# A change to a kernel

A Trainium2 kernel in raw Bass. Each change is traced through the code before it is run; then its result is given, and at the end why.

## The inputs

From the reference program:

~~~python
D_MODEL = 1024
BATCH = 1
SEQ = 512
DEPTH = 1
MLA_HEADS = 8
MLA_NOPE = 64
MLA_ROPE = 32
MLA_V = 64
MLA_Q_LORA = 512
MLA_KV_LORA = 256
DIL_HEADS = 8
DIL_HEAD_DIM = 64
DIL_PATTERNS = ((128, 1), (512, 4), (2048, 16))
DIL_WIDTH = DIL_HEADS * DIL_HEAD_DIM
MIX_WIDTH = MLA_HEADS * MLA_V + DIL_WIDTH
IN_COLS = MLA_Q_LORA + MLA_KV_LORA + MLA_ROPE + 3 * DIL_WIDTH
SPLITS = (MLA_Q_LORA,
          MLA_Q_LORA + MLA_KV_LORA,
          MLA_Q_LORA + MLA_KV_LORA + MLA_ROPE,
          MLA_Q_LORA + MLA_KV_LORA + MLA_ROPE + DIL_WIDTH,
          MLA_Q_LORA + MLA_KV_LORA + MLA_ROPE + 2 * DIL_WIDTH)
D_FF = 2816
CONV_WIDTH = 3
ROPE_THETA = 10000.0
EPS = 1e-6
Q_BLOCK = 128
NEG_INF = -1e30
DEPTH_2 = 2
MIX_WIDTH_2 = D_MODEL
DA_WIDTH = MIX_WIDTH_2 // 2
SC_WIDTH = MIX_WIDTH_2 // 4
LRU_WIDTH = MIX_WIDTH_2 - DA_WIDTH - SC_WIDTH
DA_HEAD_DIM = 64
DA_HEADS = DA_WIDTH // (2 * DA_HEAD_DIM)
NUM_BUCKETS = 32
MAX_DISTANCE = 128
SUBLN_EPS = 1e-5
SC_KERNEL = 3
def setup_inputs(seed=0):
    out = dict(first_inputs(seed))
    for name, value in second_inputs(seed + 1).items():
        if name != "x":
            out[name + "_2"] = value
    return out
def setup_inputs(seed=0):
    import zlib
    import numpy as np
    out = dict(_drawn_inputs(seed))
    spreads = {}
    factors = {'g_mix_norm': 5.883,
     'g_q_lat': 8.0,
     'g_kv_lat': 3.434,
     'g_mla_q_nope': 8.0,
     'g_mla_q_pe': 8.0,
     'g_mla_k_nope': 8.0,
     'g_mla_k_pe': 8.0,
     'g_dil_q': 8.0,
     'g_dil_k': 8.0,
     'b_conv': 4.054,
     'ffn1_norm_2': 4.244,
     'lam_k1_2': 5.199,
     'lam_k2_2': 8.0,
     'subln_gain_2': 20.081,
     'lru_conv_b_2': 113.392,
     'lru_ba_2': 200.0,
     'lru_bx_2': 200.0,
     'ffn2_norm_2': 6.284,
     'final_norm_2': 20.871,
     'lru_wa_2': 28.008,
     'lru_lambda_2': 25.312,
     'lru_conv_w_2': 8.0,
     'lru_wx_2': 8.0}
    for name, (base, spread) in spreads.items():
        noise = np.random.default_rng([zlib.crc32(name.encode()), seed]).standard_normal(out[name].shape)
        drawn = base * np.exp(spread * noise) if base else spread * noise
        out[name] = __import__('jax').numpy.asarray(drawn.astype(out[name].dtype))
    for name, factor in factors.items():
        out[name] = (out[name] * factor).astype(out[name].dtype)
    return out
~~~

## The kernel

This version passes the check below. Parts that the changes do not touch are left out, as marked.

~~~python
from contextlib import ExitStack
import math
import numpy as np
import concourse.bass as bass
from concourse import mybir
from concourse.alu_op_type import AluOpType as ALU
ACT = mybir.ActivationFunctionType
F32 = mybir.dt.float32
F32R = mybir.dt.float32r
I32 = mybir.dt.int32
P = 128
S = 512
D = 1024
DT = D // P
# ... lines 15 to 42 left out
UNIT = {name: n for n, name in enumerate(UNITS)}
# ... lines 44 to 56 left out
AT = {name: v for v, name in enumerate(STREAM)}
# ... lines 58 to 67 left out
STORED = {name: v for v, name in enumerate(stored_order())}
U_ALL = len(STORED)
def column_plan():
    at, n = {}, 0
# ... lines 72 to 74 left out
        at[name] = n
# ... lines 76 to 78 left out
    at, n = {}, 0
# ... lines 80 to 82 left out
        at[name] = n
# ... lines 84 to 87 left out
CONST = {name: n * P for n, name in enumerate(("ident", "ones", "perm64", "permq"))}
# ... lines 89 to 111 left out
    def inc(self, kind, *step, by=1):
        if kind not in self.sems:
            self.sems[kind] = self.ctx.enter_context(self.nc.semaphore("s_" + kind))
        self.count[kind] = self.count.get(kind, 0) + by
        if self.built:
            assert self.value[step] == (kind, self.count[kind]), (kind, step)
        else:
            assert step not in self.value, step
            self.value[step] = (kind, self.count[kind])
        return self.sems[kind], by
    def land(self, kind, *step):
        return self.inc(kind, *step, by=16)
    def at(self, *step):
        if not self.built:
            return None, 0
        kind, v = self.value[step]
        return self.sems[kind], v
# ... lines 129 to 133 left out
def build(nc, wstream, ada_in, x_in, pos_in, cols_in, layer_in, const_in, strip_in, bucket_in, rel_in, lru_in, y_out):
    scratch = nc.dram_tensor("bias_by_distance", (8, 640), F32, kind="Internal").ap()
    strips_dram = nc.dram_tensor("bias_strips", (8, P, S), F32, kind="Internal").ap()
    with ExitStack() as ctx:
        sig = Signals(nc, ctx)
        inc, land, at = sig.inc, sig.land, sig.at
        top = [-(-nc.sbuf_base // 64) * 64]
        def place(name, shape, dt=F32, where=None):
            if where is None:
                where = top[0]
                top[0] += -(-int(np.prod(shape[1:])) * 4 // 32) * 32
                assert top[0] <= nc.sbuf_usable_end, name
            return nc.alloc_sbuf_tensor_at(name, shape, dt, offset=where)
        raw = [place(f"raw{s}", [P, UB, P]) for s in range(2)]
        whi = [place(f"whi{s}", [P, UB, P], F32R) for s in range(2)]
        wlo = [place(f"wlo{s}", [P, UB, P], F32R) for s in range(2)]
        x = place("x", [P, DT, S])
        ahi = place("ahi", [P, DT, S], F32R)
        alo = place("alo", [P, DT, S], F32R)
        big = top[0]
        hhi = place("hhi", [P, FT, S], F32R)
        hlo = place("hlo", [P, FT, S], F32R)
        def region(name, tile, shape, dt=F32):
            return place(name, shape, dt, big + int(tile * TILE))
        const = place("const", [P, len(CONST) * P])
        cols = place("cols", [P, NCOL])
        lc = [place(f"lc{l}", [P, NLCOL]) for l in range(LAYERS)]
        bd = [place(f"bd{l}", [P, 4, P]) for l in range(LAYERS)]
        mod = place("mod", [P, 48])
# ... lines 163 to 172 stand in the diff
        stat = [place(f"stat{s}", [P, 16]) for s in range(4)]
        ps = ctx.enter_context(nc.psum_tensor("ps", [P, 8, S], F32))
        early = region("early", 0, [P, ADA_EARLY, UB, P])
        c32 = region("c32", 33.25, [P, DT, 32])
        part = [region(f"part{i}", 42 + 0.5 * i, [P, 2 * P]) for i in range(4)]
        lat_hi, lat_lo = region("lat_hi", 0, [P, 4, S], F32R), region("lat_lo", 4, [P, 4, S], F32R)
        zq, zk = region("zq", 0, [P, 4, S]), region("zk", 4, [P, 4, S])
        kpe = region("kpe", 8, [P, S])
        qn, qp, kn = region("qn", 17, [P, 4, S]), region("qp", 21, [P, 2, S]), region("kn", 4, [P, 4, S])
        qt, kt_ = region("qt", 9, [P, 8, S]), region("kt", 17, [P, 8, S])
        q_turned = region("q_turned", 35.5, [P, 2, S])
        mla_out = [(region(f"mla_hi{i}", 9 + 2 * i, [P, S], F32R), region(f"mla_lo{i}", 10 + 2 * i, [P, S], F32R)) for i in range(4)]
        vt, zv = region("vt", 25, [P, 4, S]), region("zv", 17, [P, 4, S])
        sin_dil, cos_dq, cos_dk = (region(name, 29 + n, [P, S]) for n, name in enumerate(("sin_dil", "cos_dq", "cos_dk")))
        strip_row = region("strip_row", 32, [P, S])
# ... lines 188 to 190 left out
        sin_mla, cos_q, cos_k = (region(name, 37 + n, [P, S]) for n, name in enumerate(("sin_mla", "cos_q", "cos_k")))
# ... lines 192 to 196 left out
        seed_of = {"q": region("seed_q", 40, [P, S]), "kv": rstd, "z": region("seed_z", 21, [P, S])}
        r_of = {"q": region("r_q", 40, [P, S], F32R), "kv": place("r_kv", [P, S], F32R, at_rstd), "z": region("r_z", 21, [P, S], F32R)}
# ... lines 199 to 238 left out
        def C(name, w=P):
            return const[:, CONST[name]:CONST[name] + w]
# ... lines 241 to 244 left out
        def bank(b, m=P, n=S, lo=0):
            return ps[lo:lo + m, b, 0:n]
# ... lines 247 to 291 left out
        def pe_program(pe):
            def mm3(out, s, b, m, rhi, rlo, start, stop, home=None):
                wh, wl = (w[:, b, 0:m] for w in home or (whi[s], wlo[s]))
                pe.matmul(out, wh, rhi, start=start, stop=False)
                pe.matmul(out, wl, rhi, start=False, stop=False)
                return pe.matmul(out, wh, rlo, start=False, stop=stop)
            def unit(u, banks, inputs, parts, order=range(DT), width=P):
                pe.wait_ge(*at("lo", u))
                for kt in order:
                    if inputs:
                        pe.wait_ge(*at(*inputs(kt)))
                    for m in range(2):
                        hi, lo = parts(kt)
                        ins = mm3(bank(banks[m]), u % 2, kt * 2 + m, P, hi, lo, kt == order[0], kt == order[-1], (hi_of(u), lo_of(u)))
                ins.then_inc(*inc("unit", "unit", u))
            def a_parts(kt):
# ... lines 308 to 313 stand in the diff
                pe.matmul(bank(6), C("ones"), rstd[:], start=True, stop=False)
                pe.wait_ge(*at("x_sq", key, DT - 1))
                pe.matmul(bank(6), C("ones"), sq[1][:], start=False, stop=True).then_inc(*inc("total", "total", key))
            def ada_rows(a):
                k = EARLY.index(a)
                pe.wait_ge(*at("early", a))
                if k >= 2:
                    pe.wait_ge(*at("ada_copy", EARLY[k - 2]))
                for kt in range(DT):
                    g = 32 * (kt % 4)
                    ins = pe.matmul(ps[g:g + 32, ROW_BANK[k % 2], 0:2 * P], c32[:, kt, :], early[:, a, 2 * kt:2 * kt + 2, :].rearrange("p b n -> p (b n)"),
                                    start=(kt < 4), stop=(kt >= 4))
                ins.then_inc(*inc("ada_rows", "ada_rows", a))
            def ada_columns(a):
                k = EARLY.index(a)
# ... lines 329 to 334 left out
            def warm(n):
                for _ in range(n):
                    pe.matmul(bank(7), C("ones"), x[:, 0, :], start=True, stop=True)
# ... lines 338 to 345 left out
            def ada_sums(a, b):
                pe.wait_ge(*at("ada_sum", a))
                for m in range(2):
                    ins = pe.transpose(ps[:, b, P * m:P * (m + 1)], acc(a)[:, P * m:P * (m + 1)], C("ident"))
# ... lines 350 to 353 left out
            pe.matmul(bank(1), C("ones")[0:1, :], tmp[1][0:1, :], start=True, stop=True).then_inc(*inc("pos", "pos"))
            ada_rows(4)
            pe.wait_ge(*at("x_added", DT - 1))
            total(3, "x")
# ... lines 358 to 382 left out
            for l in range(LAYERS):
                pe.wait_ge(*at("lam_products", l))
                ins = pe.matmul(ps[:, 1, 2 * l:2 * l + 2], C("ones")[0:64, :], lsmall[l][0:64, 0:2], start=True, stop=True)
# ... lines 386 to 400 left out
            pe.wait_ge(*at("rstd", "x"))
# ... lines 402 to 409 left out
            def product(t):
# ... lines 411 to 434 left out
                for n, (wh, wl, hi, lo) in enumerate(blocks):
# ... lines 436 to 481 left out
            def head_scores(h, *free):
# ... lines 483 to 488 left out
                if h > 0:
                    pe.wait_ge(*at("top", h - 1))
# ... lines 491 to 494 left out
            def pair_scores(p, step):
                if step == 0:
                    pe.wait_ge(*at("head", ("z", p - 4)))
                    pe.wait_ge(*at("head", ("z", p)))
                    pe.wait_ge(*(at("pair_top", p - 1, 1) if p > 4 else at("top", 7)))
# ... lines 500 to 506 left out
            def head_values(h, *free):
# ... lines 508 to 513 left out
                for j in range(4):
                    ins = pe.transpose(ps[:, 4, P * j:P * (j + 1)], src[:, P * j:P * (j + 1)], C("ident"))
                ins.then_inc(*inc("values", "values", h))
            def head_turn(h, banks):
                maps = E[h % 2] if h < 8 else E_pair[h // 2][h % 2]
                pe.wait_ge(*(at("exp", h) if h < 8 else at("norm", h)))
                for b in banks:
# ... lines 521 to 526 left out
                    for j in range(4):
                        if KAT[j][0] == b:
                            for i in range(j, 4):
                                src, to = QAT[i][2] + P * j, KAT[j][1] + P * (i - j)
                                ins = pe.transpose(ps[:, (3, 4, 3)[b], to:to + P], maps[:, src:src + P], C("ident"))
# ... lines 532 to 556 left out
            def pair_features(p):
                pe.wait_ge(*at("otok", p))
                for i in range(4):
                    ins = pe.transpose(ps[:, 5, P * i:P * (i + 1)], otok1[:, P * i:P * (i + 1)], C("ident"))
# ... lines 561 to 575 left out
            for n, t in enumerate(PROJECTED):
# ... lines 577 to 604 left out
            for h in range(8):
                z_half(h + 2, 0, 6, ("moved", ("z", h + 1 if h else 0)) if h < 7 else ("tile", ("z", 8)))
                if h == 0:
                    pe.wait_ge(*at("moved", ("z", 1)))
                    statistics(("z", 0), ("z", 1))
                    scale(("kn", 2), 0, ("top", 0))
# ... lines 611 to 722 left out
                pe.wait_ge(*at("sh_part"))
                pe.wait_ge(*at("x_wo", 5))
                for m in range(2):
                    ins = pe.matmul(ps[:, 4, m:m + 1], sh_part[:, P * m:P * m + P], ONE_32ND, start=True, stop=True)
                ins.then_inc(*inc("sh_mm", "sh_mm"))
            first_gate_unit()
            def feed_forward(f, a_key, before, root):
                for i in range(HALF):
                    g, v = UNIT["gate" + f, i], UNIT["up" + f, i]
                    if f == "c" and i == 1:
                        for m in range(2):
                            pe.wait_ge(*at("first_gate", m))
                    else:
                        for m in range(2):
                            pe.wait_ge(*(at("gate_out", f, i - 1, m) if i else at(*before[m])))
# ... lines 738 to 745 stand in the diff
                    if f == "c" and i in (2, 4, 6, 8):
                        ada_sums(19 + i // 2, 7)
                for c in range(4):
                    banks = (2 * (c % 2), 2 * (c % 2) + 1)
                    for m in range(2):
                        if c >= 2:
                            pe.wait_ge(*at("x_" + f, 2 * (c - 2) + m))
                        else:
                            pe.wait_ge(*at("gate_out" if c == 0 else "up_out", f, HALF - 1, m))
                    for part in range(3):
                        u = UNIT["down" + f, 3 * c + part]
                        n = min(8, FT - 8 * part)
                        pe.wait_ge(*at("lo", u))
                        if u == len(UNITS) - 1:
                            for m in range(2):
# ... lines 761 to 764 left out
                            continue
                        for kt in range(n):
                            t = 8 * part + kt
                            if c == 0:
                                pe.wait_ge(*at("hidden", f, t))
                            for m in range(2):
                                ins = mm3(bank(banks[m]), u % 2, kt * 2 + m, P, hhi[:, t, :], hlo[:, t, :], t == 0, t == FT - 1)
                        ins.then_inc(*inc("unit", "unit", u))
            feed_forward("c", "conv", [("x_wo", 0), ("x_wo", 1), ("x_wo", 2), ("x_wo", 4)], False)
            def layer(l):
                before = "x_c" if l == 0 else "x_20"
                feed_forward(f"1{l}", f"1{l}", [(before, 4 + n) for n in range(4)], True)
                in2 = [UNIT[f"in2{l}", n] for n in IN2_ORDER]
                for c in range(2):
                    for m in range(2):
# ... lines 780 to 787 stand in the diff
                    if n % 4 == 0:
                        pe.wait_ge(*at("lo", u))
                    if n == 0:
                        pe.wait_ge(*at("rstd", f"in2{l}"))
                    if n % 2 == 0 and n >= 4:
                        pe.wait_ge(*at("z2", l, 2 * IN2_ORDER[c - 1] + m))
                    for kt in range(4 * half, 4 * half + 4):
                        ins = mm3(bank(6 + m), u % 2, kt * 2 + m, P, ahi[:, kt, :], alo[:, kt, :], kt == 0, kt == DT - 1)
                    if n % 4 == 3:
                        ins.then_inc(*inc("unit", "unit", u))
                    elif half:
                        ins.then_inc(*inc("tile_mm", "z2_mm", l, 2 * IN2_ORDER[c] + m))
                def scores(h, step):
                    if step == 0:
                        pe.wait_ge(*at("z2", l, h))
# ... lines 803 to 813 left out
                def values(h, *free):
# ... lines 815 to 817 left out
                    for j in range(4):
                        ins = pe.transpose(ps[:, 4, P * j:P * (j + 1)], z2[:, 8 + h, P * j:P * (j + 1)], C("ident"))
                    ins.then_inc(*inc("values", "values2", l, h))
                def turn(h, banks, *free):
                    for step in free:
                        pe.wait_ge(*at(*step))
                    for b in banks:
                        pe.wait_ge(*(at("turned2", l, h, 0) if b == 2 else at("prob2", l, h)))
                        for j in range(4):
                            if KAT[j][0] == b:
                                for i in range(j, 4):
                                    src, to = QAT[i][2] + P * j, KAT[j][1] + P * (i - j)
                                    ins = pe.transpose(ps[:, (3, 4, 3)[b], to:to + P], EE[h % 2][0][:, src:src + P], C("ident"))
# ... lines 831 to 844 left out
                def features(h):
                    pe.wait_ge(*at("otok", l, h))
                    for i in range(4):
                        ins = pe.transpose(ps[:, 5, P * i:P * (i + 1)], otok[:, P * i:P * (i + 1)], C("ident"))
# ... lines 849 to 954 left out
            for l in range(LAYERS):
                layer(l)
            total_last("end", "x_21")
        def act_program(act):
            def split(u):
                act.wait_ge(*at("raw", AT[UNITS[u]]))
                if u == N_UP:
                    act.wait_ge(*at("pair_mix", 7))
                elif u >= 2:
                    act.wait_ge(*at("unit", u - 2))
                act.activation(hi_of(u)[:], raw[AT[UNITS[u]] % 2][:], ACT.Copy).then_inc(*inc("hi", "hi", u))
            def root(b, key):
                if key != "x":
                    act.preload_act_table_set(LOG_EXP)
                act.wait_ge(*at("total", key))
# ... lines 970 to 975 stand in the diff
                    act.wait_ge(*at(name, j))
                    if gain:
                        if j == 0 and banks_done:
                            act.wait_ge(*at(*banks_done))
                        act.activation(ahi[:, j, :], x[:, j, :], ACT.Copy, scale=gain(j)).then_inc(*inc("a_hi", "a_hi", sum_key, j))
                for m in range(2):
                    j = j0 + m
                    act.wait_ge(*at(name, j))
                    act.wait_ge(*(at("added", sum_key, j - 2) if j >= 2 else at("clear", sum_key)))
                    act.activation(sq[m][:], x[:, j, :], ACT.Square).then_inc(*inc("x_sq", "x_sq", sum_key, j))
            def unscaled(j):
                act.wait_ge(*at("x_wo", j))
                act.wait_ge(*at("gain", 1))
                if j == 4:
                    act.wait_ge(*at("unit", N_WO + 3))
                act.activation(ahi[:, j, :], x[:, j, :], ACT.Copy, scale=gcol[:, 8 + j:9 + j]).then_inc(*inc("a_hi", "a_hi", "conv0", j))
            def modulated(key, g, sh):
                for j in range(DT):
                    if j == 6:
                        act.wait_ge(*at("sh_mm"))
                        act.activation(FIRST_SHIFT, ps[:, 4, 0:2], ACT.Copy).then_inc(*inc("first_shift", "first_shift"))
# ... lines 997 to 1015 left out
            def own_gain(n, i):
                name, lo, w = (("g_q", 0, 64), ("g_q", 64, 32), ("g_k", 0, 64), ("freq_mla", 64, 32))[n]
                return act.activation(gains[w * i:w * i + w, n:n + 1], col(name)[lo:lo + w], ACT.Copy)
# ... lines 1019 to 1025 left out
            def ada_copy(a):
                k = EARLY.index(a)
                act.wait_ge(*at("ada_rows", a))
                act.activation(part[k % 4][:], ps[:, ROW_BANK[k % 2], 0:2 * P], ACT.Copy).then_inc(*inc("ada_copy", "ada_copy", a))
# ... lines 1030 to 1034 left out
            def split_half(u, e):
                act.wait_ge(*at("raw", AT[UNITS[u]]))
                w = slice(8 * e, 8 * e + 8)
                act.activation(whi[u % 2][:, w, :], raw[AT[UNITS[u]] % 2][:, w, :], ACT.Copy).then_inc(*inc("hi", *(("hi", u) if e else ("hi_half", u))))
# ... lines 1039 to 1085 left out
            for name, by, gain in (("k", "permq", "g_k"),):
                act.activation(turn_by[name][:], C(by), ACT.Copy, scale=col(gain))
            act.wait_ge(*at("own_clear"))
            act.activation(tmp[3][:, 0:64].rearrange("p (g n) -> p g n", g=4), C("ident").rearrange("p (g n) -> p g n", g=4)[:, :, 16:32], ACT.Copy, scale=-1.0,
                           accum_out=LOW_ROW).then_inc(*inc("low_row", "low_row"))
            act.wait_ge(*at("turn_clear"))
            for i in range(4):
                ins = act.activation(turn_by["q"][32 * i:32 * i + 32, 32 * i:32 * i + 32], C("permq")[64:96, 64:96], ACT.Copy, scale=col("g_q")[64:96])
            ins.then_inc(*inc("turn_by", "turn_by"))
            def latent(kind, j, b, hi, gain, u=None):
                if u is not None:
                    act.wait_ge(*at("unit", u))
                act.activation(hi[:, j, :], bank(b), ACT.Copy, scale=col(gain, j)).then_inc(*inc("lat_hi", "lat_hi", kind, j))
# ... lines 1099 to 1104 left out
            for n, (cos, sin) in enumerate(((cos_dq, sin_dil), (cos_q, sin_mla))):
# ... lines 1106 to 1113 left out
            def split_queries(g):
# ... lines 1115 to 1117 left out
                for n, (a, b, lo, w) in enumerate(QUERY_PARTS):
                    act.activation(by_tile(whi[u % 2])[:, :, a:b].rearrange("p k (h d) -> p k h d", h=4),
                                   of_queries(raw[AT["qb", g] % 2], lo, w), ACT.Copy).then_inc(*inc("hi", *(("hi", u) if n else ("hi_q", u))))
# ... lines 1121 to 1131 left out
            def projected(t):
                b = projected_bank(t)
                act.wait_ge(*(at("unit", UNIT_ENDS[t]) if t in UNIT_ENDS else at("tile_mm", t)))
                if t[0] == "v":
                    act.activation(vt[:, t[1], :], bank(b), ACT.Copy).then_inc(*inc("tile", "tile", t))
                else:
                    tile, rows, _, _, _ = source(t)
                    act.activation(tile, bank(b, rows), ACT.Copy)
                    squares(t, rows, b)
            def z_read(j, b):
                u = UNIT["z", 6 + j - j % 2]
                act.wait_ge(*(at("unit", u) if j % 2 else at("z_mm", j)))
                if j < 8:
                    act.activation((zq if j < 4 else zk)[:, j % 4, :], bank(b), ACT.Copy)
                    squares(("z", j), P, b)
                else:
                    act.activation(zv[:, j - 8, :], bank(b), ACT.Copy).then_inc(*inc("tile", "tile", ("z", j)))
            def z_move(j, b):
# ... lines 1150 to 1153 left out
                for r in range(4):
                    w, to = slice(32 * r, 32 * r + 32), 32 * (r ^ 1)
                    ins = act.activation(tmp[n % 2][to:to + 32, :], ps[w, b, :], ACT.Copy, scale=TURN_GAIN[w, j // 4:j // 4 + 1])
# ... lines 1157 to 1168 left out
            def split_kv():
                act.wait_ge(*at("raw", AT["kvb", 0]))
                act.wait_ge(*at("unit", N_KVB - 2))
                for kt in range(2):
                    for e in range(2):
                        act.activation(by_heads(whi[N_KVB % 2])[:, kt, e, :].rearrange("p (h d) -> p h d", h=8),
                                       of_heads(raw[AT["kvb", 0] % 2])[:, kt, :, e, :], ACT.Copy).then_inc(*inc("hi", *(("hi", N_KVB) if kt and e else ("hi_kv", kt, e))))
# ... lines 1176 to 1190 left out
            def head_exp(h):
                act.wait_ge(*at("top", h))
# ... lines 1193 to 1197 left out
            def head_values(h):
# ... lines 1199 to 1201 left out
                if h == 0:
                    act.wait_ge(*at("scale", "rms"))
                    act.activation(TOKEN_RMS, ps[:, 3, 0:4], ACT.Copy).then_inc(*inc("token_rms", "token_rms"))
                    act.wait_ge(*at("token_rms"))
                if h < 8:
                    for j in range(4):
                        ins = act.activation(vtok[:, j, :], ps[:, 4, P * j:P * (j + 1)], ACT.Copy, scale=TOKEN_RMS[:, j:j + 1])
                    ins.then_inc(*inc("vtok", "vtok", h))
                    return
                act.activation(vtok[:], ps[:, 4, :].rearrange("p (j d) -> p j d", j=4), ACT.Copy).then_inc(*inc("vtok", "vtok", h))
            def head_turned(h, banks=(0, 1, 2)):
# ... lines 1213 to 1219 left out
                for b in banks:
                    w, to = (256 if b == 2 else 512), 512 * b
                    act.wait_ge(*at("turn", h, b))
                    act.activation(out[:, to:to + w], ps[:, (3, 4, 3)[b], 0:w], ACT.Copy).then_inc(*inc("turned", "turned", h, b))
# ... lines 1224 to 1231 left out
            def pair_out(p):
                act.wait_ge(*(at("pair_features", p) if p < 4 else at("pair_mix", p)))
                act.activation(mla_out[p][0][:] if p < 4 else ahi[:, p, :], bank(5), ACT.Copy).then_inc(*inc("out_hi", "out_hi", p))
# ... lines 1235 to 1294 left out
            act.activation(sh_part[:], ps[:, 5, 0:2 * P], ACT.Copy).then_inc(*inc("sh_part", "sh_part"))
            modulated("conv", 8, 24)
            def convolved(f, i, m, off):
                j = 2 * i + m + off * FT
                b = 2 * off + m
                if i == 0 and off == 0:
                    act.wait_ge(*at("first_shift"))
                    act.wait_ge(*at("first_gate", m))
                    act.activation(first_gate[m][:], first_gate[m][:], ACT.Identity, bias=FIRST_SHIFT[:, m:m + 1]).then_inc(*inc("shifted", "shifted", m))
                    act.wait_ge(*at("shifted", m))
                elif m == 0:
                    act.wait_ge(*at("unit", UNIT[("up" if off else "gate") + f, i]))
                if i > 0:
                    act.wait_ge(*(at("product", f, i - 1, m) if off else at("hidden", f, 2 * i - 2 + m)))
                elif off == 0:
                    act.wait_ge(*at("a", "conv", DT - 2 + m))
                act.activation(tmp[b][:], first_gate[m][:] if i == 0 and off == 0 else bank(b), ACT.Identity, bias=col("b_conv", j), scale=col("w_conv2", j))\
                    .then_inc(*inc("conv_1", "conv_1", f, i, off, m))
# ... lines 1313 to 1318 stand in the diff
                        root(6, root_key)
                    if f == "c":
                        for m in range(2):
                            convolved(f, i, m, 0)
                    if i == 0:
                        act.preload_act_table(ACT.Silu)
                    for m in range(2):
                        act.wait_ge(*at("gate_out", f, i, m))
                        act.activation(tmp[m][:], tmp[m][:], ACT.Silu).then_inc(*inc("silu", "silu", f, i, m))
                    split(v + 2)
                    if f == "c":
                        for m in range(2):
                            convolved(f, i, m, 1)
                    for m in range(2):
                        act.wait_ge(*at("product" if f == "c" else "up_out", f, i, m))
                        act.activation(hhi[:, 2 * i + m, :], tmp[m][:], ACT.Copy).then_inc(*inc("h_hi", "h_hi", f, 2 * i + m))
                for c in range(4):
                    for part in range(3):
                        u = UNIT["down" + f, 3 * c + part]
                        if u + 2 < len(UNITS):
                            split(u + 2)
                    residual("x_" + f, gain, sum_key, None, 2 * c)
            feed_forward("c", "10", lambda j: ffn_gain("c", j))
# ... lines 1342 to 1347 stand in the diff
                split(k + 3)
                def exp(h, step):
                    act.wait_ge(*at("top2", l, h, step))
                    for m in range(2):
                        st, e = stat[2 * (h % 2) + m], EE[h % 2][m]
                        for i in TWO_ROWS[step][0]:
                            w = slice(QAT[i][2], QAT[i][2] + P * (i + 1))
                            ins = act.activation(e[:, w], e[:, w], ACT.Exp, bias=st[:, 4 + i:5 + i], accum_out=st[:, 8 + i:9 + i])
                    ins.then_inc(*inc("exp", "exp2", l, h, step))
                def values(h):
                    act.wait_ge(*at("values2", l, h))
                    if h > 0:
                        act.wait_ge(*at("mix2", l, h - 1))
                    act.activation(vtok2[:], ps[:, 4, :].rearrange("p (j d) -> p j d", j=4), ACT.Copy).then_inc(*inc("vtok", "vtok2", l, h))
                def turned(h, banks=(0, 1, 2)):
                    if h > 0 and 0 in banks:
                        act.wait_ge(*at("mix2", l, h - 1))
                    for b in banks:
                        w, to = (256 if b == 2 else 512), 512 * b
                        act.wait_ge(*at("turn2", l, h, b))
                        act.activation(PT2[:, to:to + w], ps[:, (3, 4, 3)[b], 0:w], ACT.Copy).then_inc(*inc("turned", "turned2", l, h, b))
# ... lines 1369 to 1380 left out
                def head_out(h):
                    act.wait_ge(*at("features", l, h))
                    act.activation(mixed_parts(h)[0], bank(5), ACT.Copy, scale=lsmall[l][:, 6:7]).then_inc(*inc("mixed_hi", "mixed_hi", l, h))
                def split_mixed(n):
                    act.wait_ge(*at("mixed", l, n))
                    act.activation(mixed_parts(n)[0], z2[:, MIXED_AT[n], :], ACT.Copy).then_inc(*inc("mixed_hi", "mixed_hi", l, n))
# ... lines 1387 to 1408 left out
                def conv_in(f):
                    act.wait_ge(*at("conv_p", l, f))
                    act.activation(z2[:, 16 + f, :], z2[:, 18 + f, :], ACT.Copy, scale=lcol(l, "sc_w", 4 + f)).then_inc(*inc("sc_1", "sc_1", l, f))
# ... lines 1412 to 1483 left out
        def dve_program(dve):
            def split(u):
                dve.wait_ge(*at("hi", u))
                r = AT[UNITS[u]] % 2
                dve.tensor_tensor(lo_of(u)[:], raw[r][:], hi_of(u)[:].bitcast(F32), ALU.subtract).then_inc(*inc("lo_dve", "lo", u))
            def root(key):
                dve.wait_ge(*at("total_read", key))
                if key == "x":
                    dve.tensor_scalar(sq[0][:], bank(3), -0.5 / D, -0.5e-6, ALU.mult, ALU.add).then_inc(*inc("rstd", "mean", key))
                    dve.tensor_tensor(sq[1][:], rstd[:], rstd[:], ALU.mult).then_inc(*inc("rstd", "seed_2", key))
                    dve.wait_ge(*at("seed_2", key))
                    dve.tensor_tensor(sq[1][:], sq[1][:], sq[0][:], ALU.mult).then_inc(*inc("rstd", "seed_m", key))
                    dve.wait_ge(*at("seed_m", key))
                    dve.scalar_tensor_tensor(rstd[:], sq[1][:], 1.5, rstd[:], ALU.add, ALU.mult).then_inc(*inc("rstd", "rstd", key))
                    return
                if key not in ("wo", "end"):
                    dve.wait_ge(*at("added", key, DT - 1))
                dve.tensor_tensor(sq[1][:], rstd[:], rstd[:], ALU.mult).then_inc(*inc("rstd", "seed_2", key))
                dve.wait_ge(*at("seed_2", key))
# ... lines 1503 to 1508 stand in the diff
                dve.wait_ge(*at("x_sq", key, j))
                dve.wait_ge(*(at("added", key, j - 1) if j else at("clear", key)))
                dve.tensor_tensor(rstd[:], rstd[:], sq[j % 2][:], ALU.add).then_inc(*inc("added", "added", key, j))
            def residual(step, name, scale, gain, sum_key, j0):
                dve.wait_ge(*at(*step))
                if sum_key == "end" and j0 == DT - 2:
                    j = DT - 2
                    dve.scalar_tensor_tensor(x[:, j, :], bank(2), scale(j), x[:, j, :], ALU.mult, ALU.add).then_inc(*inc("x", name, j))
                    add_square("end", j)
                    dve.wait_ge(*at("unit", len(UNITS) - 1))
                    dve.scalar_tensor_tensor(x[:, j + 1, :], bank(3), scale(j + 1), x[:, j + 1, :], ALU.mult, ALU.add)\
                        .then_inc(*inc("x", name, j + 1))
                    return
                for m in range(2):
                    dve.scalar_tensor_tensor(x[:, j0 + m, :], bank(2 * (j0 // 2 % 2) + m), scale(j0 + m), x[:, j0 + m, :], ALU.mult, ALU.add)\
                        .then_inc(*inc("x", name, j0 + m))
                if gain:
                    for m in range(2):
                        j = j0 + m
                        dve.wait_ge(*at("a_hi", sum_key, j))
                        dve.scalar_tensor_tensor(alo[:, j, :], x[:, j, :], gain(j), ahi[:, j, :].bitcast(F32), ALU.mult, ALU.subtract)\
# ... lines 1530 to 1532 left out
            def modulated(key, root_key, n_gain, g, sh):
                dve.wait_ge(*at("rstd", root_key))
                dve.wait_ge(*at("gain", n_gain))
                for j in range(DT + 1):
                    if j < DT:
                        if j >= 4:
                            dve.wait_ge(*at("a", key, j - 4))
                        dve.scalar_tensor_tensor(tmp[j % 4][:], x[:, j, :], gcol[:, g + j:g + j + 1], rstd[:], ALU.mult, ALU.mult)\
                            .then_inc(*inc("scaled", "scaled", key, j))
                    if j > 0:
                        n = j - 1
                        dve.wait_ge(*at("a_hi", key, n))
                        dve.scalar_tensor_tensor(alo[:, n, :], tmp[n % 4][:], mod[:, sh + n:sh + n + 1], ahi[:, n, :].bitcast(F32),
                                                 ALU.add, ALU.subtract).then_inc(*inc("a", "a", key, n))
# ... lines 1547 to 1585 left out
            def first_scaled(j):
                dve.wait_ge(*at("gain0", j // 2))
                dve.wait_ge(*(at("a", "first", j - 4) if j >= 4 else at("rstd", "x")))
                dve.scalar_tensor_tensor(tmp[j % 4][:], x[:, j, :], gcol[:, j:j + 1], rstd[:], ALU.mult, ALU.mult)\
                    .then_inc(*inc("scaled", "scaled", "first", j))
            def first_low(j):
                dve.wait_ge(*at("a_hi", "first", j))
                dve.scalar_tensor_tensor(alo[:, j, :], tmp[j % 4][:], mod[:, j:j + 1], ahi[:, j, :].bitcast(F32), ALU.add, ALU.subtract)\
                    .then_inc(*inc("a", "a", "first", j))
            def x_added(j):
                dve.wait_ge(*at("x_sq", "x", j))
                if j == 1:
                    dve.tensor_tensor(rstd[:], SQUARES[0][:], SQUARES[1][:], ALU.add).then_inc(*inc("x_added", "x_added", j))
                else:
                    dve.wait_ge(*at("x_added", j - 1))
                    dve.tensor_tensor(rstd[:], rstd[:], SQUARES[j % 4][:], ALU.add).then_inc(*inc("x_added", "x_added", j))
            def split_half(u, e):
                dve.wait_ge(*at(*(("hi", u) if e else ("hi_half", u))))
                w = slice(8 * e, 8 * e + 8)
                dve.tensor_tensor(wlo[u % 2][:, w, :], raw[AT[UNITS[u]] % 2][:, w, :], whi[u % 2][:, w, :].bitcast(F32), ALU.subtract)\
# ... lines 1606 to 1614 left out
            for n, f in enumerate((col("freq_dil"), gains[:, 3:4])):
# ... lines 1616 to 1665 left out
            def latent(kind, j, b, hi, lo, gain):
                dve.wait_ge(*at("lat_sq", kind, j))
                dve.scalar_tensor_tensor(lo[:, j, :], bank(b), col(gain, j), hi[:, j, :].bitcast(F32), ALU.mult, ALU.subtract)\
                    .then_inc(*inc("lat_lo", "lat_lo", kind, j))
            def angle(n):
# ... lines 1671 to 1677 left out
                for i, c in enumerate((C1, C2, C3)):
# ... lines 1679 to 1689 left out
            for n, (cos, other, g, g_other) in enumerate(((cos_dq, cos_dk, col("g_dq"), col("g_dk")), (cos_q, cos_k, gains[:, 1:2], col("g_k")))):
# ... lines 1691 to 1694 left out
            def split_queries(g):
                u = N_QB + g
                for n, (a, b, lo, w) in enumerate(QUERY_PARTS):
                    hi, low = (by_tile(v[u % 2])[:, :, a:b].rearrange("p k (h d) -> p k h d", h=4) for v in (whi, wlo))
                    dve.wait_ge(*(at("hi", u) if n else at("hi_q", u)))
                    dve.tensor_tensor(low, of_queries(raw[AT["qb", g] % 2], lo, w), hi.bitcast(F32), ALU.subtract)\
# ... lines 1701 to 1704 left out
            for l in range(LAYERS):
# ... lines 1706 to 1722 left out
                dve.tensor_tensor(a[:, 12:14], a[:, 12:14], a[:, 18:20], ALU.subtract).then_inc(*inc("decay", "decay_t3", l))
# ... lines 1724 to 1726 left out
                dve.tensor_tensor(a[:, 4:5], a[:, 2:3], a[:, 3:4], ALU.subtract).then_inc(*inc("decay", "lam_d", l))
# ... lines 1728 to 1779 left out
            for kt in range(2):
                for e in range(2):
                    hi, lo = (by_heads(w[N_KVB % 2])[:, kt, e, :].rearrange("p (h d) -> p h d", h=8) for w in (whi, wlo))
                    dve.tensor_tensor(lo, of_heads(raw[AT["kvb", 0] % 2])[:, kt, :, e, :], hi.bitcast(F32), ALU.subtract)\
# ... lines 1784 to 1801 left out
            def head_top(h):
# ... lines 1803 to 1818 left out
                dve.tensor_scalar(st[:, 4:8], st[:, 0:4], -1.0, None, ALU.mult).then_inc(*inc("top", "top", h))
            def pair_top(p, step):
# ... lines 1821 to 1837 left out
                ins.then_inc(*inc("top", "pair_top", p, step))
# ... lines 1839 to 1859 left out
            def pair_out(p):
                hi, lo = mla_out[p] if p < 4 else (ahi[:, p, :], alo[:, p, :])
                dve.wait_ge(*at("out_hi", p))
                dve.tensor_tensor(lo[:] if p < 4 else lo, bank(5), (hi[:] if p < 4 else hi).bitcast(F32), ALU.subtract).then_inc(*inc("out_lo", "out_lo", p))
# ... lines 1864 to 1936 left out
            def unscaled(j):
                dve.wait_ge(*at("a_hi", "conv0", j))
                dve.scalar_tensor_tensor(alo[:, j, :], x[:, j, :], gcol[:, 8 + j:9 + j], ahi[:, j, :].bitcast(F32), ALU.mult, ALU.subtract)\
# ... lines 1940 to 1955 left out
            for j in range(4, DT - 1):
                x_wo(9 + j)
                add_square("wo", j)
            for j in range(4, DT):
                unscaled(j)
            root("wo")
            modulated("conv", "wo", 1, 8, 24)
            def convolve(f, i, off):
                for d, w in ((1, "w_conv1"), (2, "w_conv0")):
                    for m in range(2):
                        j, b = 2 * i + m + off * FT, 2 * off + m
                        dve.wait_ge(*(at("conv_1", f, i, off, m) if d == 1 else at("conv_2", f, i, off, m)))
                        dve.scalar_tensor_tensor(tmp[b][:, d:], first_gate[m][:, 0:S - d] if i == 0 and off == 0 else bank(b, n=S - d), col(w, j), tmp[b][:, d:], ALU.mult, ALU.add)\
                            .then_inc(*(inc("conv", "conv_2", f, i, off, m) if d == 1 else
                                        inc("conv", "up_out" if off else "gate_out", f, i, m)))
# ... lines 1971 to 1976 stand in the diff
                        if i == 0:
                            dve.wait_ge(*at("unit", g))
                            for m in range(2):
                                dve.tensor_tensor(first_gate[m][:], bank(m), rstd[:], ALU.mult).then_inc(*inc("first_gate", "first_gate", m))
                        split(g + 2)
                        convolve(f, i, 0)
                        split(v + 2)
                        convolve(f, i, 1)
                        for m in range(2):
                            dve.wait_ge(*at("silu", f, i, m))
                            dve.wait_ge(*at("up_out", f, i, m))
                            dve.tensor_tensor(tmp[m][:], tmp[m][:], tmp[2 + m][:], ALU.mult).then_inc(*inc("product", "product", f, i, m))
                        if i in (2, 4, 6, 8):
                            ada_total(19 + i // 2, 7)
                    else:
                        if i == 0:
                            if root_key:
                                root(root_key)
                        split(g + 2)
                        dve.wait_ge(*at("unit", g))
                        if i == 0:
                            dve.wait_ge(*at("rstd", root_key))
                        for m in range(2):
                            if i > 0:
                                dve.wait_ge(*at("hidden", f, 2 * i - 2 + m))
                            dve.tensor_tensor(tmp[m][:], bank(m), rstd[:], ALU.mult).then_inc(*inc("gate_out", "gate_out", f, i, m))
# ... lines 2003 to 2008 left out
                    for m in range(2):
# ... lines 2010 to 2012 left out
                        dve.tensor_tensor(hlo[:, 2 * i + m, :], tmp[m][:], hhi[:, 2 * i + m, :].bitcast(F32), ALU.subtract)\
# ... lines 2014 to 2025 left out
            def layer(l):
                feed_forward(f"1{l}", f"in2{l}", f"1{l}")
                k = UNIT[f"in2{l}", IN2_ORDER[0]]
                def z_out(t):
# ... lines 2030 to 2034 left out
                    dve.tensor_tensor(z2[:, t, :], bank(2 * n + m if n < 2 else 6 + m), rstd[:], ALU.mult).then_inc(*inc("z2", "z2", l, t))
                def top(h, step):
# ... lines 2037 to 2054 left out
                    ins.then_inc(*inc("top", "top2", l, h, step))
# ... lines 2056 to 2089 left out
                def head_out(h):
                    hi, lo = mixed_parts(h)
                    dve.wait_ge(*at("mixed_hi", l, h))
                    dve.scalar_tensor_tensor(lo, bank(5), lsmall[l][:, 6:7], hi.bitcast(F32), ALU.mult, ALU.subtract)\
                        .then_inc(*inc("mixed_lo", "mixed_lo", l, h))
                def split_mixed(n):
                    hi, lo = mixed_parts(n)
                    dve.wait_ge(*at("mixed_hi", l, n))
                    dve.tensor_tensor(lo, z2[:, MIXED_AT[n], :], hi.bitcast(F32), ALU.subtract).then_inc(*inc("mixed_lo", "mixed_lo", l, n))
# ... lines 2099 to 2120 left out
                def conv_out(f):
                    dve.wait_ge(*at("sc_1", l, f))
                    for d in range(1, 3):
                        if d > 1:
                            dve.wait_ge(*at("sc_tap", l, f, d - 1))
                        dve.scalar_tensor_tensor(z2[:, 16 + f, d:], z2[:, 18 + f, 0:S - d], lcol(l, "sc_w", 2 * (2 - d) + f), z2[:, 16 + f, d:],
                                                 ALU.mult, ALU.add)\
                            .then_inc(*inc("sc_tap", "sc_tap", l, f, d))
                    dve.wait_ge(*at("sc_tap", l, f, 2))
                    dve.tensor_tensor(z2[:, 14 + f, :], z2[:, 16 + f, :], z2[:, 14 + f, :], ALU.mult).then_inc(*inc("mixed", "mixed", l, 4 + f))
                def gated(f):
                    dve.wait_ge(*at("gelu", l, f))
                    dve.wait_ge(*at("scan", l, f))
                    dve.tensor_tensor(z2[:, 12 + f, :], tmp[2][:], z2[:, 12 + f, :], ALU.mult).then_inc(*inc("mixed", "mixed", l, 6 + f))
                def x_part(c):
# ... lines 2136 to 2141 stand in the diff
                z_out(0)
                z_out(1)
                z_out(4)
                z_out(5)
                split(k + 3)
                top(0, 0)
                z_out(8)
                top(0, 1)
                z_out(9)
                split(k + 4)
                prob(0)
                z_out(2)
                top(1, 0)
                z_out(3)
                split(k + 5)
# ... lines 2157 to 2159 left out
                top(1, 1)
# ... lines 2161 to 2166 left out
                top(2, 0)
# ... lines 2168 to 2172 left out
                top(2, 1)
# ... lines 2174 to 2179 left out
                top(3, 0)
# ... lines 2181 to 2185 left out
                top(3, 1)
# ... lines 2187 to 2228 left out
            dve.wait_ge(*at("rstd", "end"))
            for j in range(DT):
                dve.wait_ge(*at("x_sq", "end", j))
                dve.scalar_tensor_tensor(x[:, j, :], x[:, j, :], col("final", j), rstd[:], ALU.mult, ALU.mult).then_inc(*inc("y", "y", j))
        def pool_program(pool):
# ... lines 2234 to 2262 left out
            by_quarter = C("ident").rearrange("p (g n) -> p g n", g=4)
            pool.tensor_tensor(own[:, 3:4], C("ident")[:, 2:3], C("ident")[:, 3:4], ALU.add).then_inc(*inc("constants", "own_a"))
            pool.tensor_tensor(own[:, 7:8], C("ident")[:, 18:19], C("ident")[:, 19:20], ALU.add).then_inc(*inc("constants", "own_b"))
# ... lines 2266 to 2269 left out
            pool.tensor_tensor(sel[:, ROW_ONE + 24:ROW_ONE + 25], C("ident")[:, 70:71], C("ident")[:, 86:87], ALU.add).then_inc(*inc("constants", "row_one"))
# ... lines 2271 to 2304 left out
            for n, w in enumerate((slice(0, 2), slice(2, 8))):
# ... lines 2306 to 2310 left out
            pool.wait_ge(*at("top", 7))
# ... lines 2312 to 2315 left out
            def feed_forward(f):
                if f == "c":
                    return
                for i in range(HALF):
                    for m in range(2):
                        pool.wait_ge(*at("silu", f, i, m))
                        pool.tensor_tensor(tmp[m][:], tmp[m][:], rstd[:], ALU.mult).then_inc(*inc("silu_r", "silu_r", f, i, m))
# ... lines 2323 to 2388 left out
def blocks_of(w, order):
    out = np.zeros((len(order), P, P), w.dtype)
    for n, b in enumerate(order):
# ... lines 2392 to 2450 left out
def constants():
    ident = np.eye(P)
    ones = np.ones((P, P))
    blk64 = np.kron(np.eye(2), np.ones((64, 64)) / 64)
# ... lines 2455 to 2465 left out
    const = np.concatenate([ident, ones, blk64, blkq, perm64, permq], 1).astype(np.float32)
# ... lines 2467 to 2481 left out
def kernel(**inputs):
# ... lines 2483 to 2498 left out
    for l in range(LAYERS):
        lam = np.zeros((4, P), np.float32)
        for n, name in enumerate(("lam_q1_2", "lam_k1_2", "lam_q2_2", "lam_k2_2")):
# ... lines 2502 to 2509 left out
        for n, name in enumerate(("lru_wa_2", "lru_wx_2")):
# ... lines 2511 to 2535 left out
~~~

## The check

Each version is built for the chip and then run in the instruction-level simulator with its race detector on. The run must end, and the outputs must be finite and agree with the reference within bounds. A version can fail by a data race, a semaphore race, a deadlock, NaN or inf, wrong values, a read of memory that it has not written, or a refusal by the build. The simulator fills memory that was never written with NaN and refuses most reads of bytes that still belong to an earlier tile.

## Change 1, to the kernel above

~~~diff
--- before.py
+++ after.py
@@ -163,10 +163,14 @@
         gcol = place("gcol", [P, 16])
         small = place("small", [P, 16])
         own = place("own", [P, 16])
+        at_sel = top[0]
         sel = place("sel", [P, 250])
+        ones_r = place("ones_r", [P, P], F32R, at_sel + 64 * 4)
         gains = place("gains", [P, 4])
         lsmall = [place(f"lsmall{l}", [P, 32]) for l in range(LAYERS)]
+        at_sq = top[0]
         sq = [place(f"sq{s}", [P, S]) for s in range(2)]
+        sum_hi, sum_lo = (place(name, [P, S], F32R, at_sq + n * S * 4) for n, name in enumerate(("sum_hi", "sum_lo")))
         tmp = [place(f"tmp{s}", [P, S]) for s in range(4)]
         at_rstd = top[0]
         rstd = place("rstd", [P, S])
@@ -308,6 +312,11 @@
                 return ahi[:, kt, :], alo[:, kt, :]
             def total(b, key):
                 pe.matmul(bank(b), C("ones"), rstd[:], start=True, stop=True).then_inc(*inc("total", "total", key))
+            def total_halves(b, key):
+                pe.wait_ge(*at("ones_r"))
+                pe.wait_ge(*at("sum_lo", key))
+                pe.matmul(bank(b), ones_r[:], sum_hi[:], start=True, stop=False)
+                pe.matmul(bank(b), ones_r[:], sum_lo[:], start=False, stop=True).then_inc(*inc("total", "total", key))
             def total_last(key, last):
                 pe.wait_ge(*at("added", key, DT - 2))
                 pe.wait_ge(*at(last, 3))
@@ -738,8 +747,7 @@
                     if f != "c" or i > 0:
                         unit(g, (0, 1), (lambda kt: ("a", a_key, kt)) if i == 0 else None, a_parts)
                     if i == 0 and root:
-                        pe.wait_ge(*at("added", a_key, DT - 1))
-                        total(6, a_key)
+                        total_halves(6, a_key)
                     for m in range(2):
                         pe.wait_ge(*(at("up_out", f, i - 1, m) if i else at(*before[2 + m])))
                     unit(v, (2, 3), (lambda kt: ("a", a_key, kt)) if f == "c" and i == 0 else None, a_parts)
@@ -780,8 +788,7 @@
                         pe.wait_ge(*at(f"x_1{l}", 4 + 2 * c + m))
                     unit(in2[c], (2 * c, 2 * c + 1), (lambda kt: ("a", f"in2{l}", kt)) if c == 0 else None, a_parts)
                     if c == 0:
-                        pe.wait_ge(*at("added", f"in2{l}", DT - 1))
-                        total(6, f"in2{l}")
+                        total_halves(6, f"in2{l}")
                 def quarter(n):
                     c, m, half = 2 + n // 4, n // 2 % 2, n % 2
                     u = in2[c]
@@ -970,6 +977,11 @@
                 act.activation(rstd[:], bank(b), ACT.Ln, bias=EPS if key == "x" else 0.0, scale=1.0 / D).then_inc(*inc("total_read", "mean_log", key))
                 act.wait_ge(*at("mean_log", key))
                 act.activation(rstd[:], rstd[:], ACT.Exp, scale=-0.5).then_inc(*inc("total_read", "total_read", key))
+            def halves(key):
+                if key == "10":
+                    act.activation(ones_r[:], C("ones"), ACT.Copy).then_inc(*inc("ones_r", "ones_r"))
+                act.wait_ge(*at("added", key, DT - 1))
+                act.activation(sum_hi[:], rstd[:], ACT.Copy).then_inc(*inc("sum_hi", "sum_hi", key))
             def residual(name, gain, sum_key, banks_done, j0=0):
                 for m in range(2 if gain else 0):
                     j = j0 + m
@@ -1313,6 +1325,8 @@
             def feed_forward(f, sum_key, gain, root_key=None):
                 for i in range(HALF):
                     g, v = UNIT["gate" + f, i], UNIT["up" + f, i]
+                    if i == 0 and root_key:
+                        halves(root_key)
                     if f != "c" or i > 0:
                         split(g + 2)
                     if i == 0 and root_key:
@@ -1342,6 +1356,7 @@
             def layer(l):
                 feed_forward(f"1{l}", f"in2{l}", lambda j: ffn_gain(f"1{l}", j), f"1{l}")
                 k = UNIT[f"in2{l}", IN2_ORDER[0]]
+                halves(f"in2{l}")
                 split(k + 2)
                 root(6, f"in2{l}")
                 act.preload_act_table_set(LOG_EXP)
@@ -1503,6 +1518,9 @@
                 dve.scalar_tensor_tensor(sq[1][:], bank(6), -0.5 / D, sq[1][:], ALU.mult, ALU.mult).then_inc(*inc("rstd", "seed_m", key))
                 dve.wait_ge(*at("seed_m", key))
                 dve.scalar_tensor_tensor(rstd[:], sq[1][:], 1.5, rstd[:], ALU.add, ALU.mult).then_inc(*inc("rstd", "rstd", key))
+            def halves(key):
+                dve.wait_ge(*at("sum_hi", key))
+                dve.tensor_tensor(sum_lo[:], rstd[:], sum_hi[:].bitcast(F32), ALU.subtract).then_inc(*inc("sum_lo", "sum_lo", key))
             def clear(key):
                 dve.memset(rstd[:], D * 1e-6 / P).then_inc(*inc("clear", "clear", key))
             def add_square(key, j):
@@ -1971,6 +1989,8 @@
             def feed_forward(f, sum_key, root_key=None):
                 for i in range(HALF):
                     g, v = UNIT["gate" + f, i], UNIT["up" + f, i]
+                    if i == 0 and root_key:
+                        halves(root_key)
                     if f == "c":
                         if i in (2, 4, 6, 8):
                             ada_acc(19 + i // 2)
@@ -2136,6 +2156,7 @@
                     u = UNIT[f"wout{l}", c // 4]
                     dve.wait_ge(*(at("unit", u) if c % 4 == 3 else at("out_part", l, c)))
                     dve.tensor_tensor(x[:, c, :], bank(OUT_BANK[c]), x[:, c, :], ALU.add).then_inc(*inc("x_part", "x_part2", l, c))
+                halves(f"in2{l}")
                 split(k + 2)
                 root(f"in2{l}")
                 dve.wait_ge(*at("rstd", f"in2{l}"))
~~~

### Trace

Step 1. The hunks in order.
- Placement: `at_sel` records the start of `sel`. `ones_r` (F32R, [128,128], 512 bytes per partition) goes at `at_sel + 256`. `sum_hi` and `sum_lo` (F32R, [128,512]) go at `at_sq` and `at_sq + 2048`.
- PE: new `total_halves(b, key)` with waits on `ones_r` and `sum_lo`, and two matmuls into one bank.
- PE feed-forward: the wait on `added` and `total(6, ...)` are replaced.
- PE layer: the same replacement for `in2{l}`.
- ACT: new `halves(key)` writes `ones_r` once and `sum_hi` per key.
- ACT feed-forward and layer: `halves` is called before the first split.
- DVE: new `halves(key)` writes `sum_lo`.
- DVE feed-forward and layer: `halves` is called before the split and root.

Step 2. Addresses. `sel` is 250*4 = 1000 bytes, rounded to 1024. `ones_r` covers bytes 256 to 767, which are columns 64 to 191 of `sel`. Each `sq` is 512*4 = 2048 bytes, already a multiple of 32, so `sum_hi` equals `sq[0]` and `sum_lo` equals `sq[1]` exactly. An explicit `where` skips the advance of `top`, so total space does not grow.

Step 3. Names and counts. The keys are "10", "in20", "20", "11", "in21" and "21". `inc("ones_r", "ones_r")` stores step `("ones_r",)`, which `at("ones_r")` looks up. It runs only for key "10", hence value 1. `sum_hi` and `sum_lo` each rise 1 to 6 on one engine in call order. PE calls with `a_key` = "1{l}", and ACT and DVE with `root_key` = "1{l}", the same string. In `feed_forward("c", ..., False)` neither side calls the new code. Every wait has one producer with a monotonic count.

Step 4. Does ACT overwrite squares still being read? For "10", the last squares are j = 6 into `sq[0]` and j = 7 into `sq[1]`. DVE's `added` 7 waits on `added` 6, which read `sq[0]`. ACT's `act.wait_ge(*at("added", key, DT - 1))` precedes the `sum_hi` write. Both readers are complete there. The same wait publishes the finished `rstd` that ACT copies.

Step 5. DVE writes `sum_lo` over `sq[1]`. It waits on `sum_hi`, which follows `added` 7, so its own earlier read of `sq[1]` and its write of `rstd` are complete. This matters because the Trainium skill's Vector engine page says the DRAIN does not make same-engine read-after-write safe; here the semaphore chain through ACT does so.

Step 6. PE reads. `total_halves` waits for `sum_lo`, which implies `sum_hi` and `added` 7, so the removed wait is retained transitively. Any bank 6 release that hung on `added` 7 is kept too. `ones_r` has its own wait. `start=True, stop=False` is followed by `start=False, stop=True` on the same full bank. No matmul to bank 6 stands between them. The increment is on the second, and the skill's TensorE page states that matmuls complete in program order, so `total` covers both reads.

Step 7. Can `rstd` be overwritten while DVE still subtracts from it? ACT's root waits on `total` before writing `rstd` by `Ln`. `total` follows the PE wait on `sum_lo`, which fires after the subtraction. ACT's own `sum_hi` read is before that as well. This access is ordered.

Step 8. Can DVE's root overwrite `sum_lo` under PE? `sq[1]` is written at `seed_2`, after `dve.wait_ge(*at("total_read", key))`. ACT raises that only after `total`. PE has therefore finished with both halves. The next ACT square into `sq[0]` is also later on ACT than its wait on `total`, and in `residual` waits on `clear` for j < 2. The next group starts only after these reads.

Step 9. Is there a cycle from moving a wait ahead of the splits? At "10", ACT stops on `added` 7, which needs `x_sq` 7, already issued on ACT in `residual`. That needs `x_c` 7 and hence the last down unit u = g-1. Its split was issued two units before, and the down loop's final `split(u + 2)` also covers g+1. PE's unit g needs `lo` for g, issued in the down loop, and `a` values from the earlier residual. Only g+2 stands behind `halves`, and unit g does not need it. DVE waits on `sum_hi`, issued by ACT before `split(g + 2)`. PE issues unit g first and total after; ACT's `split(g + 2)` waits for unit g and not for `total`.

Step 10. The `in2{l}` case. PE issues `unit(in2[0], (0,1))`, whose weights k come from the last down part's split, then waits for `sum_lo`. ACT calls `halves`, `split(k + 2)`, `root`; DVE does the same in that order. The last residual has issued `added` 7 before. For l = 1 the same order holds with counts 4 to 6. No circular wait appears.

Step 11. Operand rules. Both matmul operands are F32R tiles, each written through an F32R output: ACT Copy for `ones_r` and `sum_hi`, DVE subtract for `sum_lo`. The subtract reads two SBUF tensors starting at partition 0. The output is 512 fp32 columns, one bank. Copy is in every activation table set, as the ScalarE page states, so the loaded set is irrelevant.

Step 12. Values. The entries 1.0 are exact in the rounded format. The high part rounds the sum and the low part restores the remainder, as the kernel's weight splits do. The residual rounding is second order. All sums remain positive with the cleared value D*1e-6/P included, so `Ln` keeps a positive argument.

Step 13. The `ones_r` bytes. The printed uses of `sel`, such as the pool write at `ROW_ONE + 24`, are setup work long before "10". ACT writes `ones_r` after all eight `x_c` squares of the first feed-forward, behind PE, DVE and pool dependencies of the first block. Whether some left-out line reads columns 64 to 191 in layers 0 or 1, or lacks an order with ACT, cannot be decided from the printed text. No printed line in `layer` reads `sel`.

Step 14. Weighing. The riskiest new access is `ones_r` over `sel`; only its timing is visible, and no printed reader conflicts. The `sq` overlays are closed by `at("added", key, DT - 1)` on one side and by `total` then `total_read` on the other. No fault is met in the printed lines, so the version is expected to pass, with the remaining doubt on hidden `sel` users.

Verdict before the run: it passes the check (chance of passing: 84 in 100).

### Result

The version passed the check. It also gave the right result on a Trainium2 chip.

## Why change 1 passed

A near version read memory that it had not written, or went out of bounds:

~~~text
RuntimeError: Attempt to read data for sbuf tensor ones_r_61 (id: 18) accessed memory that's potentially conflicting with
  - const_60 (line 146, 
~~~

From that version to this one:

~~~diff
--- before.py
+++ after.py
@@ -156,7 +156,5 @@
         def region(name, tile, shape, dt=F32):
             return place(name, shape, dt, big + int(tile * TILE))
-        at_ones = top[0] + CONST["ones"] * 4
         const = place("const", [P, len(CONST) * P])
-        ones_r = place("ones_r", [P, P], F32R, at_ones)
         cols = place("cols", [P, NCOL])
         lc = [place(f"lc{l}", [P, NLCOL]) for l in range(LAYERS)]
@@ -166,5 +164,7 @@
         small = place("small", [P, 16])
         own = place("own", [P, 16])
+        at_sel = top[0]
         sel = place("sel", [P, 250])
+        ones_r = place("ones_r", [P, P], F32R, at_sel + 64 * 4)
         gains = place("gains", [P, 4])
         lsmall = [place(f"lsmall{l}", [P, 32]) for l in range(LAYERS)]
@@ -314,4 +314,5 @@
                 pe.matmul(bank(b), C("ones"), rstd[:], start=True, stop=True).then_inc(*inc("total", "total", key))
             def total_halves(b, key):
+                pe.wait_ge(*at("ones_r"))
                 pe.wait_ge(*at("sum_lo", key))
                 pe.matmul(bank(b), ones_r[:], sum_hi[:], start=True, stop=False)
@@ -978,4 +979,6 @@
                 act.activation(rstd[:], rstd[:], ACT.Exp, scale=-0.5).then_inc(*inc("total_read", "total_read", key))
             def halves(key):
+                if key == "10":
+                    act.activation(ones_r[:], C("ones"), ACT.Copy).then_inc(*inc("ones_r", "ones_r"))
                 act.wait_ge(*at("added", key, DT - 1))
                 act.activation(sum_hi[:], rstd[:], ACT.Copy).then_inc(*inc("sum_hi", "sum_hi", key))
~~~

The easiest place to break was `ones_r`, a second name for bytes that another tile owns. The check refuses most reads of bytes that still belong to an earlier tile, and the message shows that refusal: the near version placed `ones_r` at `at_ones`, over the ones block of `const`, and never wrote it. Its matmul was refused, with `ones_r_61` and `const_60` named.

Here `ones_r` lies at `at_sel + 64 * 4`. ACT fills it with `act.activation(ones_r[:], C("ones"), ACT.Copy)` at key "10", and PE holds at `pe.wait_ge(*at("ones_r"))`. Since `const` keeps its own bytes, `C("ones")` stays readable. The copy covers columns 64 to 191 of the 250 in `sel`. That no later reader needs them rests on left-out lines and on the passing run.

The other two overlays are written before use as well. `sum_hi` over `sq[0]` follows `act.wait_ge(*at("added", key, DT - 1))`, after the last square has been added. `sum_lo` over `sq[1]` follows `sum_hi`, and PE waits for `sum_lo`. The root rewrites `rstd` and `sq[1]` only after `total`, whose increment sits on the second matmul; the Trainium skill's TensorE page has matmuls complete in program order.

The trace in hindsight. The forecast was right. Steps 2 and 13 decided it: the placement and the ACT write at key "10". Steps 4, 5, 7 and 8 close the `sq` overlays and the rewrite of `rstd`.

Step 10 is false in "whose weights k come from the last down part's split": that part has u = k-1, so its `split(u + 2)` gives k+1; k came from the part before. The conclusion stands.

The unit order in steps 9 and 10 rests on the left-out `UNITS`, and step 13 on left-out users of `sel`. The passing run settles that no conflict with them was met in the simulator, and the chip run gave the right result.

To carry over. When a change adds a second name over an existing tile's bytes, check that those bytes are written through the new name before its first read, that the reader waits for that write, and that the old name is not read afterwards unless the bytes are first written again through it. Equal contents under the old name did not satisfy the simulator here.
